# A change to a kernel

A Trainium2 kernel in Tile. Each change is traced through the code before it is run; then its result is given, and at the end why.

## The inputs

From the reference program:

~~~python
D_MODEL = 2048
BATCH = 1
SEQ = 256
DEPTH = 1
N_MEM = 256
N_MIXERS = 2
EXPAND = 2
INNER = EXPAND * D_MODEL
XA_HEADS = 4
XA_WIDTH = INNER // 4
XA_DIM = XA_WIDTH // XA_HEADS
MIX_WIDTH = INNER - XA_WIDTH
DN_HEAD_DIM = 128
DN_V_HEADS = MIX_WIDTH // DN_HEAD_DIM
DN_QK_HEADS = DN_V_HEADS // 2
DN_QK_WIDTH = DN_QK_HEADS * DN_HEAD_DIM
DN_CONV = 4
DN_CHUNK = 64
DN_MIX_COLS = 2 * DN_QK_WIDTH + MIX_WIDTH + 2 * DN_V_HEADS
DN_PROJ = DN_MIX_COLS + XA_WIDTH + INNER
SB_HEAD_DIM = 128
SB_HEADS = MIX_WIDTH // SB_HEAD_DIM
SB_BLOCK = 128
SB_MIX_COLS = 3 * MIX_WIDTH
SB_PROJ = SB_MIX_COLS + XA_WIDTH + INNER
EPS = 1e-6
D_MIX = D_MODEL
D_POOL = D_MIX // 2
POOL_WINDOWS = (2, 4, 8, 16)
N_POOL_GROUPS = len(POOL_WINDOWS)
POOL_GROUP = D_POOL // N_POOL_GROUPS
D_ATTN = D_MIX - D_POOL
N_HEADS = 8
HEAD_DIM = D_ATTN // N_HEADS
IDX_HEADS = 16
IDX_DIM = 64
INDEXER_SCALE = (IDX_HEADS * IDX_DIM) ** -0.5
MAX_TOPK = 256
Q_BLOCK = 128
N_BUCKETS = 32
MAX_DISTANCE = 128
def setup_inputs(seed=0):
    out = dict(first_inputs(seed))
    for name, value in second_inputs(seed + 1).items():
        if name != "x":
            out[name + "_2"] = value
    return out
def setup_inputs(seed=0):
    import zlib
    import numpy as np
    out = dict(_drawn_inputs(seed))
    spreads = {}
    factors = {'mem_norm_g': 8.0,
     'xa_q_norm_g': 8.0,
     'xa_k_norm_g': 8.0,
     'dn_out_norm_g': 3.756,
     'ln2_b_2': 2.79}
    for name, (base, spread) in spreads.items():
        noise = np.random.default_rng([zlib.crc32(name.encode()), seed]).standard_normal(out[name].shape)
        drawn = base * np.exp(spread * noise) if base else spread * noise
        out[name] = __import__('jax').numpy.asarray(drawn.astype(out[name].dtype))
    for name, factor in factors.items():
        out[name] = (out[name] * factor).astype(out[name].dtype)
    return out
~~~

## The kernel

This version passes the check below. Parts that the changes do not touch are left out, as marked.

~~~python
import math
from contextlib import ExitStack
import numpy as np
import concourse.bass as bass
import concourse.tile as tile
from concourse import mybir
from concourse._compat import with_exitstack
F32 = mybir.dt.float32
F32R = mybir.dt.float32r
U32 = mybir.dt.uint32
I32 = mybir.dt.int32
AF = mybir.ActivationFunctionType
OP = mybir.AluOpType
AX = mybir.AxisListType
PSUM = bass.MemoryType.PSUM
DRAM = bass.MemoryType.DRAM
D = 2048
T = 256
KT = D // 128
NQK = 12
NV = 24
XH = 4
NEG = -1e30
EPS = 1e-6
LN_EPS = 1e-5
ALPHA = 2.0 ** 0.25
GRP = 2
EARLY = 4
KO = list(range(24, 32)) + list(range(24))
FILL = {"x": [12], 0: [0], 1: [1], 2: [2], 3: [3], 4: [13], 5: [14], 6: [15], 9: [4], 10: [5], 11: [6, 7, 8, 9, 10, 11]}
class Stream:
    def __init__(self, nc, act, dve, pool, granules, raw_bufs, split_bufs):
        self.nc, self.act, self.dve, self.src = nc, act, dve, granules
        self.nl = self.ns = self.ng = 0
        self.raw, self.parts = {}, {}
        self.raw_slots = [(pool, f"wraw{n}") for n in range(raw_bufs)]
        self.split_slots = [(pool, f"{n}") for n in range(split_bufs)]
        self.extra, self.until = [], 0
    def lend(self, pool, until):
        n = len(self.raw_slots)
        assert n == len(self.split_slots)
        self.extra, self.until = [(pool, "x")], until // (n * n + n) * (n * n + n)
    def _slots(self, kind, n):
        return kind + self.extra if n < self.until else kind
    def _load(self):
        if self.nl < len(self.src):
            slots = self._slots(self.raw_slots, self.nl)
            pool, name = slots[self.nl % len(slots)]
            t = pool.tile([128, 1024], F32, name="wraw" + name)
            self.nc.sync.dma_start(out=t, in_=self.src[self.nl])
            self.raw[self.nl] = t
            self.nl += 1
    def _split(self):
        if self.ns < len(self.src):
            while self.nl < min(self.ns + len(self._slots(self.raw_slots, self.ns)), len(self.src)):
                self._load()
            r = self.raw.pop(self.ns)
            slots = self._slots(self.split_slots, self.ns)
            pool, name = slots[self.ns % len(slots)]
            h = pool.tile([128, 1024], F32R, name="wh" + name)
            l = pool.tile([128, 1024], F32R, name="wl" + name)
            self.act.activation(out=h, in_=r, func=AF.Copy)
            self.dve.follow("A")
            self.dve.tensor_tensor(out=l, in0=r, in1=h.bitcast(F32), op=OP.subtract)
            self.parts[self.ns] = (h, l)
            self.ns += 1
    def prime(self, n):
        while self.nl < n:
            self._load()
    def next(self):
        while self.ns < min(self.ng + len(self._slots(self.split_slots, self.ns)), len(self.src)):
            self._split()
        p = self.parts.pop(self.ng)
        self.ng += 1
        return p
class Paced:
    def __init__(self, engine, name, clk, price):
        self.engine, self.name, self.clk, self.price = engine, name, clk, price
    def follow(self, other):
        self.clk[self.name] = max(self.clk[self.name], self.clk[other] + 0.1)
    def __getattr__(self, op):
        f = getattr(self.engine, op)
        clk, name = self.clk, self.name
        def call(*a, **kw):
            if "out" in kw:
                clk[name] = max(clk[name], clk["P"]) + self.price(op, kw)
            return f(*a, **kw)
        return call
def _free(ap):
    return int(np.prod(ap.shape[1:]))
def _pe_price(op, kw):
    n = _free(kw["out"])
    return 0.43e-3 * n if kw.get("lhsT", kw["out"]).dtype == F32R else 1.7e-3 * n * (0.5 if op == "transpose" else 1.0)
@with_exitstack
def tile_blocks(ctx, tc, P, out, dbg=None, stop=None):
    nc = tc.nc
    clk = {e: 0.0 for e in "PAVG"}
    pe = Paced(nc.tensor, "P", clk, _pe_price)
    act = Paced(nc.scalar, "A", clk, lambda op, kw: 0.05 if op == "dma_start" else 0.22 + 0.75e-3 * _free(kw["out"]))
    dve = Paced(nc.vector, "V", clk, lambda op, kw: 0.16 + 1.04e-3 * max(
        _free(kw[n]) for n in ("out", "in_", "in_values") if n in kw))
    pool = Paced(nc.gpsimd, "G", clk, lambda op, kw: 1.0 if op == "dma_start" else 0.2 + 2.2e-3 * _free(kw["out"]))
    dbg = dbg or {}
    def ident_act(out, in_, scale=1.0, bias=0.0):
        act.activation(out=out, in_=in_, func=AF.Identity, scale=scale, bias=bias)
    def copy_act(out, in_):
        act.activation(out=out, in_=in_, func=AF.Copy)
    def tt(out, a, b, op):
        dve.tensor_tensor(out=out, in0=a, in1=b, op=op)
    def ts(out, a, s1, s2=None, op0=OP.mult, op1=OP.add):
        if s2 is None:
            dve.tensor_scalar(out=out, in0=a, scalar1=s1, scalar2=None, op0=op0)
        else:
            dve.tensor_scalar(out=out, in0=a, scalar1=s1, scalar2=s2, op0=op0, op1=op1)
    def stt(out, a, s, b, op0, op1, accum=None):
        if accum is None:
            dve.scalar_tensor_tensor(out=out, in0=a, scalar=s, in1=b, op0=op0, op1=op1)
        else:
            dve.scalar_tensor_tensor(out=out, in0=a, scalar=s, in1=b, op0=op0, op1=op1, accum_out=accum)
    ctx.enter_context(tc.manual_schedule())
    const = ctx.enter_context(tc.tile_pool(name="const", bufs=1))
    wpool = ctx.enter_context(tc.tile_pool(name="w", bufs=1))
    psp = ctx.enter_context(tc.tile_pool(name="psp", bufs=1, space=PSUM))
    dram = ctx.enter_context(tc.tile_pool(name="dram", bufs=1, space=DRAM))
# ... lines 125 to 128 left out
    def _take(side):
        s = free.pop(0)
        t = psp.tile([128, 512], F32, name=f"bank{s}")
        held[id(t)] = (s, side, t)
        side_held[0] += side
        return t
    def put(*ts_):
        for t in ts_:
            s, side, _ = held.pop(id(t))
            side_held[0] -= side
            free.append(s)
    def get(n=1):
        while side_held[0] + n > cap[0] or len(free) < n:
            yield
        b = [_take(1) for _ in range(n)]
        return b if n > 1 else b[0]
    def bank():
        n = 0
        while not free:
            pump()
            n += 1
            assert n < 1000
        return _take(0)
# ... lines 152 to 158 left out
    ident = const.tile([128, 128], F32, name="ident")
    pool.memset(ident, 0.0)
    pool.affine_select(out=ident, in_=ident, compare_op=OP.not_equal, fill=1.0, base=0,
                       pattern=[[-1, 128]], channel_multiplier=1)
    tri = const.tile([128, 128], F32, name="tri")
    pool.memset(tri, 1.0)
    pool.affine_select(out=tri, in_=tri, compare_op=OP.is_ge, fill=0.0, base=0,
                       pattern=[[1, 128]], channel_multiplier=-1)
    ones = const.tile([128, 128], F32, name="ones")
    pool.memset(ones, 1.0)
    def rsqrt_dve(y, z, wk):
        ts(wk.bitcast(U32), z.bitcast(U32), 1, None, op0=OP.logical_shift_right)
        ts(y.bitcast(I32), wk.bitcast(I32), -1.0, float(0x5F3759DF))
        for _ in range(3):
            tt(wk, z, y, OP.mult)
            stt(wk, wk, -0.5, y, OP.mult, OP.mult)
            stt(y, wk, 1.5, y, OP.add, OP.mult)
    sides = []
    mark = [0.0]
    def pump(n=1):
        for _ in range(n):
            if clk["P"] == mark[0]:
                clk["P"] += 0.4
            mark[0] = clk["P"]
            for g in list(sides):
                try:
                    next(g)
                except StopIteration:
                    sides.remove(g)
    def after(us):
        t = clk["P"] + us
        while clk["P"] < t:
            yield
    def on(engines="", lat=0.3):
        t = max([clk["P"]] + [clk[e] for e in engines]) + lat
        while clk["P"] < t:
            yield
    def spare(e, us):
        while clk[e] > clk["P"] + us:
            yield
    def wait(n):
        yield from after(n * 1.3)
    def drain(g=None):
        while (g in sides) if g is not None else sides:
            pump()
    def later(done, c, m, pt):
        yield from on()
        keep = done(c, m, pt)
        if hasattr(keep, "send"):
            keep = yield from keep
        if not keep:
            put(pt)
    def wstat(n, xh, xl, nk, done, side=1, pre=None):
        for c0 in range(0, n, 2):
            m = min(2, n - c0)
            pt = bank()
            for c in range(m):
                for g in range(nk // 8):
                    wh, wl = (t.rearrange("p (k e) -> p k e", e=128) for t in ws.next())
                    for k in range(8):
                        kk = g * 8 + k
                        if pre is not None and c0 + c == 0:
                            pre(kk)
                        for i, (a, b) in enumerate(((wh, xh), (wh, xl), (wl, xh))):
                            pe.matmul(out=pt[:, c * 256:(c + 1) * 256], lhsT=a[:, k, :], rhs=b[:, kk, :],
                                      start=(kk == 0 and i == 0), stop=(kk == nk - 1 and i == 2))
                        if k % 2 == 1:
                            pump(side)
            sides.append(later(done, c0, m, pt))
    def wide(n, xh, xl, nk, done, pre=None):
        for c in range(n):
            pts = [bank() for _ in range(4)]
            for kk in range(nk):
                wh, wl = ws.next()
                if pre is not None and c == 0:
                    pre(kk)
                for e in range(8):
                    o = pts[e // 2][:, e % 2 * 256:e % 2 * 256 + 256]
                    for i, (a, b) in enumerate(((wh, xh), (wh, xl), (wl, xh))):
                        pe.matmul(out=o, lhsT=a[:, e * 128:e * 128 + 128], rhs=b[:, kk, :],
                                  start=(kk == 0 and i == 0 and e % 2 == 0),
                                  stop=(kk == nk - 1 and i == 2 and e % 2 == 1))
                    if e % 2 == 1:
                        pump()
            for e in range(4):
                sides.append(later(done, c * 8 + e * 2, 2, pts[e]))
    def xstat(n, xh, xl, nk, done, side=1, pre=None):
        for c in range(n):
            pts = [bank(), bank()]
            for g in range(nk // 2):
                wh, wl = (t.rearrange("p (k e) -> p k e", e=512) for t in ws.next())
                for k in range(2):
# ... lines 251 to 253 left out
                    for m in range(2):
                        sl = slice(m * 128, m * 128 + 128)
                        for i, (a, b) in enumerate(((xh, wh), (xh, wl), (xl, wh))):
                            pe.matmul(out=pts[m], lhsT=a[:, kk, sl], rhs=b[:, k, :],
                                      start=(kk == 0 and i == 0), stop=(kk == nk - 1 and i == 2))
                    pump(side)
            for m in range(2):
                sides.append(later(done, c, m, pts[m]))
    hs = ExitStack()
    ctx.callback(hs.close)
    hp = hs.enter_context(tc.tile_pool(name="hp", bufs=1))
    hh = hp.tile([128, KT, T], F32R, name="hh")
    hl = hp.tile([128, KT, T], F32R, name="hl")
    wx = ExitStack()
    ctx.callback(wx.close)
    ws.lend(wx.enter_context(tc.tile_pool(name="wx", bufs=1)), start.get("w_q", len(granules)))
    b1 = ExitStack()
    ctx.callback(b1.close)
    p1 = b1.enter_context(tc.tile_pool(name="p1", bufs=1))
    y_t = p1.tile([128, 32, T], F32, name="y")
    ssx = p1.tile([128, 2, XH], F32, name="ssx")
    taps = p1.tile([128, 48, 4], F32, name="taps")
    gcols = p1.tile([128, 2 * KT + 5], F32, name="gcols")
    act.dma_start(out=gcols, in_=P["gcols"])
    og = gcols[:, 2 * KT:2 * KT + 1]
    copy_act(ones, ones)
    gqk = p1.tile([128, 2], F32, name="gqk")
    tt(gqk, gcols[:, 2 * KT + 1:2 * KT + 3], gcols[:, 2 * KT + 3:2 * KT + 5], OP.mult)
    pk = ExitStack()
    kvp = pk.enter_context(tc.tile_pool(name="kvp", bufs=1, side="right"))
    mh = kvp.tile([128, KT, T], F32R, name="mh")
    ml = kvp.tile([128, KT, T], F32R, name="ml")
# ... lines 286 to 289 left out
    ssm = kvp.tile([128, 2, 4], F32, name="ssm")
    zm = kvp.tile([128, 2], F32, name="zm")
    rsm = kvp.tile([128, 2], F32, name="rsm")
    wkm = kvp.tile([128, 2], F32, name="wkm")
    def split_mem(k):
        if k in (3, 7):
            act.dma_start(out=mraw[:, k + 5:k + 9, :], in_=P["memT"][:, k + 5:k + 9, :])
        if k < KT:
            g = gcols[:, KT + k:KT + k + 1]
            ident_act(mh[:, k, :], mraw[:, k, :], scale=g)
            dve.follow("A")
            stt(ml[:, k, :], mraw[:, k, :], g, mh[:, k, :].bitcast(F32), OP.mult, OP.subtract)
    state = {"gates": False, "kv": 0, "rsm": False, "h": 0, "prep": 0, "done": 0, "inv": 0, "merged": 0, "kvm": False, "ssx": 0, "xa": 0, "evac": 0}
    def prep_h():
        yield from after(14)
        mtok = [kvp.tile([128, D], F32, name="mtok", tag=("kTm", "xqT")[m]) for m in range(2)]
# ... lines 306 to 310 left out
        for m in range(2):
            for c in range(4):
                sl = mtok[m][:, c * 512:c * 512 + 512]
                act.activation(out=sl, in_=sl, func=AF.Square, accum_out=ssm[:, m, c:c + 1])
                yield from spare("A", 2)
        yield from on("A")
        dve.reduce_sum(out=zm, in_=ssm, axis=AX.X)
        ts(zm, zm, 1.0 / D, EPS)
        rsqrt_dve(rsm, zm, wkm)
        state["rsm"] = True
        sq = [kvp.tile([128, 4, T], F32, name="sq", bufs=2) for _ in range(2)]
# ... lines 322 to 329 left out
        yield from on("V", 2.5)
        ps = yield from get()
        pe.matmul(out=ps[:, :T], lhsT=ones, rhs=sq[0][:, 0, :], start=True, stop=True)
        yield from on()
        zz = kvp.tile([128, T], F32, name="zz")
        rx = kvp.tile([128, T], F32, name="rx")
        wkx = kvp.tile([128, T], F32, name="wkx")
# ... lines 337 to 348 left out
    ktok = kvp.tile([128, 2, 1024], F32, name="ktok")
    kTm = []
    vtok = kvp.tile([128, 2, 1024], F32, name="vtok")
    def kv_done(c, m, pt):
        while not state["rsm"]:
            yield
        yield from on("V")
        dst = ktok if c < 2 else vtok
        ident_act(dst[:, m, (c % 2) * 512:(c % 2) * 512 + 512], pt, scale=rsm[:, m:m + 1])
        if c == 1 and m == 1:
            sides.append(k_norm())
        state["kv"] += 1
    def k_norm():
        kTm.append(kvp.tile([128, 8, T], F32, name="kTm"))
        sqj = kvp.tile([128, 256], F32, name="sqj")
        ssk = kvp.tile([128, 2, XH], F32, name="ssk")
        rk = kvp.tile([128, 2, XH], F32, name="rk")
        wk = kvp.tile([128, 2, XH], F32, name="wk")
# ... lines 367 to 393 left out
    if stop == "kv":
        return
    def bc(ap, shape):
        return ap.to_broadcast(shape)
    gsm = {n: p1.tile([128, NV, 2], F32, name="g_" + n)
           for n in ("g", "beta", "gc", "E", "nE", "dec", "w0", "w1", "w2")}
    adt = p1.tile([128, 2, NV], F32, name="adt")
    act.dma_start(out=adt, in_=bass.AP(tensor=P["adt"].tensor, offset=P["adt"].offset,
                                       ap=[[0, 128], [NV, 2], [1, NV]]))
    gcd = dram.tile([NV * 2, 128], F32, name="gcd")
    def gates(abT):
        yield from on("A")
        ps = yield from get()
# ... lines 407 to 425 left out
        ps = yield from get()
# ... lines 427 to 437 left out
        gct = kvp.tile([48, 128], F32, name="gct")
# ... lines 439 to 444 left out
    def ab_done(c0, m, pt):
        abT = kvp.tile([48, T], F32, name="abT")
        copy_act(abT, pt[:48, :T])
        sides.append(gates(abT))
    def xq_ss(h, sq):
        yield from on("A")
        ps = yield from get()
        for t in range(2):
            for c in range(2):
                pe.matmul(out=ps[:, t:t + 1], lhsT=sq[:, c, t * 128:t * 128 + 128], rhs=ones[:, :1],
                          start=(c == 0), stop=(c == 1))
        yield from on()
        dve.tensor_copy(out=ssx[:, :, h], in_=ps[:, 0:2])
        put(ps)
        state["ssx"] += 1
    def xq_done(c0, m, pt):
        sq = p1.tile([128, 2, T], F32, name="xsq", bufs=2)
        act.activation(out=sq, in_=pt.rearrange("p (c t) -> p c t", c=2), func=AF.Square)
        for c in range(2):
            ident_act(xqT[:, c0 + c, :], pt[:, c * T:(c + 1) * T], scale=gqk[:, c:c + 1])
        sides.append(xq_ss(c0 // 2, sq))
    xdone = set()
    def zx_done(c0, m, pt):
        yv = y_t[:, 24 + c0:26 + c0, :]
        pv = pt.rearrange("p (c t) -> p c t", c=2)
        if c0 in xdone:
            z = p1.tile([128, 2, T], F32, name="xsq", bufs=2)
            act.activation(out=z, in_=pv, func=AF.Silu)
            tt(yv, yv, z, OP.mult)
        else:
            act.activation(out=yv, in_=pv, func=AF.Silu)
        xdone.add(c0)
    rqx = p1.tile([128, 2, XH], F32, name="rqx")
    zqx = p1.tile([128, 2, XH], F32, name="zqx")
    def cross_scale():
        while state["ssx"] < XH or not state["kvm"] or state["kv"] < 8:
            yield
        yield from on("AV")
        ts(ssx, ssx, 1.0 / 256, EPS)
        rsqrt_dve(rqx, ssx, zqx)
        ts(rqx, rqx, 1.0 / 16)
        state["rq"] = True
    def cross(lane):
        for h in range(lane, XH, 4):
# ... lines 489 to 497 left out
            mx = kvp.tile([128, 2], F32, name=f"mx{lane}")
            sm = kvp.tile([128, 2], F32, name=f"smx{lane}")
# ... lines 500 to 532 left out
    def need_h(k):
        while state["h"] <= k:
            pump()
    wide(1, hh, hl, KT, lambda c, m, pt: xq_done(c, m, pt), pre=need_h)
    xqT = kvp.tile([128, 8, T], F32, name="xqT")
# ... lines 538 to 543 left out
    NB = 8
    XD = 8.0
    WD, WA = 3, 2
    dn_stack = ExitStack()
    ctx.callback(dn_stack.close)
    dnp = dn_stack.enter_context(tc.tile_pool(name="dnp", bufs=1, side="right"))
    Xgs = [dnp.tile([128, 4 * GRP, 128], F32, name=f"Xg{n}") for n in range(2)]
    XTgs = [dnp.tile([128, 4 * GRP, 64], F32, name=f"XTg{n}") for n in range(2)]
# ... lines 552 to 554 left out
    HT = {}
    def conv(pt, ch, acc):
        for c in range(2):
            ident_act(acc[:, c, :], pt[:, c * T:(c + 1) * T], scale=taps[:, ch[c], 3:4])
        yield from on("A")
        for c in range(2):
            for s in (1, 2, 3):
                stt(acc[:, c, s:], pt[:, c * T:(c + 1) * T - s], taps[:, ch[c], 3 - s:4 - s], acc[:, c, s:],
                    OP.mult, OP.add)
            yield
        put(pt)
        yield from on("V")
    def head_done(i):
        def f(c0, m, pt):
            cv = dnp.tile([128, 2, T], F32, name="cv", bufs=3)
            if c0 == 0:
                HT[i] = {}
                def qk_side():
                    yield from conv(pt, (i, 12 + i), cv)
                    for t in range(2):
                        HT[i][t] = dnp.tile([128, 2, 128], F32, name=f"qk{t}", bufs=(2, NB)[t])
                        act.activation(out=HT[i][t], in_=cv[:, :, t * 128:t * 128 + 128], func=AF.Silu)
                sides.append(qk_side())
            else:
                HT[i]["vf"] = cv
                def v_side():
                    yield from conv(pt, (24 + 2 * i, 25 + 2 * i), cv)
                    act.activation(out=cv, in_=cv, func=AF.Silu)
                    yield from on("A")
                    state["evac"] = i + 1
                sides.append(v_side())
            return True
# ... lines 587 to 589 left out
    def z_done(i, pt):
# ... lines 591 to 593 left out
        pv = pt.rearrange("p (c t) -> p c t", c=2)
# ... lines 595 to 597 left out
        elif i in odone:
            z = p1.tile([128, 2, T], F32, name="xsq", bufs=2)
        else:
            while state["prep"] < NQK:
                yield
            z = dnp.tile([128, 2, T], F32, name="zl", tag="cv" if i >= NQK - 3 else "gr", bufs=3 if i >= NQK - 3 else 2)
        act.activation(out=z, in_=pv, func=AF.Silu)
        put(pt)
        while i not in odone:
# ... lines 607 to 610 left out
    M = 4 * GRP
    NP = 4 * M
    scr_l = dram.tile([NQK // GRP, M, 4, 32, 32], F32, name="scr_l")
    scr_x = dram.tile([NQK // GRP, M, 4, 8, 4, 32], F32, name="scr_x")
    def gate_rows(i):
        gr = dnp.tile([128, 4, 128], F32, name="gr", bufs=2)
        pool.dma_start(out=gr, in_=bass.AP(tensor=gcd.tensor, offset=gcd.offset + 4 * i * 128,
                                           ap=[[0, 128], [128, 4], [1, 128]]))
        return gr
    def preps():
# ... lines 621 to 623 left out
        for i in range(NQK):
# ... lines 625 to 632 left out
            sq = dnp.tile([128, T], F32, name="sqq", tag="scr")
# ... lines 634 to 645 left out
            sm = {n: dnp.tile([128, 2], F32, name="sm_" + n, bufs=NB) for n in ("zk", "r2", "sk", "wk", "eq")}
            junk = dnp.tile([128, 128], F32, name="junk", tag="scr")
# ... lines 648 to 654 left out
            s = dnp.tile([128, 2, 2], F32, name="s", bufs=NB)
            ds = dnp.tile([128, 2, 1], F32, name="ds", bufs=NB)
# ... lines 657 to 659 left out
            kt = dnp.tile([128, 128], F32, name="kt", bufs=NB)
# ... lines 661 to 676 left out
            lq = dnp.tile([128, 4, 2, 128], F32, name="lq", bufs=NB)
# ... lines 678 to 692 left out
    def inverts():
        for gi in range(NQK // GRP):
            while state["prep"] < (gi + 1) * GRP:
                yield
            Lb = dnp.tile([4 * NP, 32, 32], F32, name="Lb")
            for q in range(4):
                pool.dma_start(out=Lb[q * NP:(q + 1) * NP], in_=scr_l[gi].rearrange("m b j c -> (m b) j c"))
            X = dnp.tile([4 * NP, 8, 32], F32, name="Xs")
            pool.tensor_copy(out=X, in_=eye4)
            yield from on("G", 2.5)
            for j in range(31):
                n, w = j // 4 + 1, 31 - j
                tmp = dnp.tile([4 * NP, 128], F32, name="itmp")
# ... lines 706 to 726 left out
    def merges():
        for gi in range(NQK // GRP):
            while state["inv"] <= gi:
                yield
            yield from merge(gi)
            state["merged"] = gi + 1
    def recurs():
        for gi in range(NQK // GRP):
            while state["merged"] <= gi:
                yield
            for pr in range(0, GRP, 2):
                yield from pair(gi, pr)
    def merge(gi):
        Xg, XTg = Xgs[gi % 2], XTgs[gi % 2]
        heads = range(gi * GRP, gi * GRP + GRP)
        LQ = [HT[h]["lq"][:, a, 1, :] for h in heads for a in range(4)]
# ... lines 743 to 749 left out
        Cb = dnp.tile([128, M, 64], F32, name="Cb")
# ... lines 751 to 765 left out
        C2 = dnp.tile([128, M, 64], F32, name="Cb")
# ... lines 767 to 784 left out
    def pair(gi, pr):
        i0 = gi * GRP + pr
        hs = [HT[i0], HT[i0 + 1]]
        def X(a, v, t):
            return Xgs[gi % 2][:, 4 * (pr + a) + 2 * v + t, :]
        u0 = dnp.tile([128, 2, 2, 128], F32, name="u0", bufs=1)
        u0d = dnp.tile([128, 2, 2, 128], F32, name="u0d", bufs=1)
        S = dnp.tile([128, 2, 2, 128], F32, name="S", bufs=1)
        tq = dnp.tile([128, 2, 2, 128], F32, name="tq", bufs=1)
        ps = yield from get()
# ... lines 795 to 823 left out
        ps = yield from get()
# ... lines 825 to 843 left out
        sso = dnp.tile([128, 2, 4], F32, name="sso", bufs=1)
        rso = dnp.tile([128, 2, 4], F32, name="rso", bufs=1)
        wko = dnp.tile([128, 2, 4], F32, name="wko", bufs=1)
        jk = dnp.tile([128, 128], F32, name="jk", tag="scr")
# ... lines 848 to 878 left out
    eye4 = dnp.tile([4 * NP, 8, 32], F32, name="eye4")
# ... lines 880 to 892 left out
    def split_y(k, n):
        copy_act(n[0], y_t[:, KO[k], :])
        dve.follow("A")
        tt(n[1], y_t[:, KO[k], :], n[0].bitcast(F32), OP.subtract)
    pts = [[bank(), bank()] for _ in range(2)]
    def out_mm(c, k0, k1, yh, yl, pre=None):
        for k in range(k0, k1, 2):
            wh, wl = (t.rearrange("p (k e) -> p k e", e=512) for t in ws.next())
            for kk in range(2):
                if pre is not None:
                    pre(k + kk)
                for m in range(2):
                    sl = slice(m * 128, m * 128 + 128)
                    for i, (a, b) in enumerate(((yh, wh), (yh, wl), (yl, wh))):
                        pe.matmul(out=pts[c % 2][m], lhsT=a[:, k - k0 + kk, sl], rhs=b[:, kk, :],
                                  start=(k + kk == 0 and i == 0), stop=(k + kk == 31 and i == 2))
                pump()
# ... lines 910 to 921 left out
    p2 = p2s.enter_context(tc.tile_pool(name="p2", bufs=1, side="right"))
    x1s = ExitStack()
    ctx.callback(x1s.close)
    x1p = x1s.enter_context(tc.tile_pool(name="x1p", bufs=1))
    x1 = x1p.tile([128, 2, D], F32, name="x1")
    act.dma_start(out=x1, in_=P["x"].rearrange("m p d -> p m d"))
    yh = p2.tile([128, 16, T], F32R, name="yh")
    yl = p2.tile([128, 16, T], F32R, name="yl")
    gh = x1p.tile([128, KT, T], F32R, name="gh")
    gl = x1p.tile([128, KT, T], F32R, name="gl")
    def x1_done(c, m, pt):
        sl = x1[:, m, c * 512:c * 512 + 512]
        tt(sl, sl, pt, OP.add)
        if m == 1:
            sides.append(x1_t(c))
# ... lines 937 to 953 left out
    def need(k):
        while have[0] <= k:
            pump()
# ... lines 957 to 976 left out
    p3 = p3s.enter_context(tc.tile_pool(name="p3", bufs=1, side="right"))
    kiT = p3.tile([128, T], F32, name="kiT")
    wiT = p3.tile([16, T], F32, name="wiT")
    wi = p3.tile([128, 2, 16], F32, name="wi")
# ... lines 981 to 985 left out
    bias = p3.tile([128, 8, T], F32, name="bias")
    lmask = p3.tile([128, 128], F32, name="lmask")
    pool.memset(lmask, 0.0)
    pool.affine_select(out=lmask, in_=lmask, compare_op=OP.is_ge, fill=NEG, base=0,
                       pattern=[[-1, 128]], channel_multiplier=1)
    psc = p3.tile([128, 8], F32, name="psc")
    act.dma_start(out=psc, in_=P["pool_scale"])
    relb = p3.tile([32, 8], F32, name="relb")
    act.dma_start(out=relb, in_=P["rel_bias"])
    hot = p3.tile([32, 384], F32, name="hot", tag="pl", bufs=2)
    act.dma_start(out=hot, in_=P["bucket_hot"])
    inv = p3.tile([128, 16], F32, name="inv")
    pool.iota(inv, pattern=[[1, 16]], base=1, channel_multiplier=0, allow_small_or_imprecise_dtypes=True)
    bias_d = dram.tile([8, 128, 384], F32, name="bias_d")
    st2 = {"idx": False, "sel": [False, False], "qkv": False, "mixed": 0, "ready": [0] * 6}
    def bias_build():
        rb = p3.tile([32, 8, 128], F32, name="rb", tag="pT2")
        dve.tensor_copy(out=rb, in_=bc(relb[:, :, None], [32, 8, 128]))
        yield from on("V")
        for h in range(8):
# ... lines 1006 to 1008 left out
            bt = p1.tile([128, 384], F32, name="bt", tag="xsq", bufs=2)
# ... lines 1010 to 1018 left out
    def idx_done(c0, m, pt):
        c0 += 2
        if c0 < 10:
            copy_act(qiT[:, c0 - 2:c0, :], pt.rearrange("p (c t) -> p c t", c=2))
            if c0 == 8:
                sides.append(select(0))
                sides.append(select(1))
        elif c0 < 18:
            copy_act(qT[:, c0 - 10:c0 - 8, :], pt.rearrange("p (c t) -> p c t", c=2))
        else:
            copy_act(kT[:, c0 - 18:c0 - 16, :], pt.rearrange("p (c t) -> p c t", c=2))
    def ki_done(c0, m, pt):
        copy_act(kiT, pt[:, :T])
        copy_act(wiT, pt[64:80, :T])
        pool.dma_start(out=kiT[64:128, :], in_=kiT[:64, :])
        sides.append(wi_t())
    def wi_t():
        yield from on("A")
        ps = yield from get()
        for t in range(2):
            pe.transpose(out=ps[:, t * 16:t * 16 + 16], in_=wiT[:16, t * 128:t * 128 + 128], identity=ident[:16, :16])
        yield
        ts(wi, ps[:, :32].rearrange("p (t h) -> p t h", t=2), 1.0 / 32)
        put(ps)
        st2["idx"] = True
    SEL = {}
    def select(t):
# ... lines 1046 to 1049 left out
        sc = p3.tile([128, T], F32, name=f"sc{t}")[:, :ns]
        for hp in range(0, 8, 2):
# ... lines 1052 to 1059 left out
            for e in range(2):
                rl = p1.tile([128, 2, T], F32, name="rl", tag="xsq", bufs=2)
# ... lines 1062 to 1077 left out
        m8 = p3.tile([128, 8], F32, name="m8", bufs=2)
# ... lines 1079 to 1086 left out
    def attend(t):
        while t not in SEL or not st2["qkv"]:
# ... lines 1089 to 1092 left out
        L = p3.tile([128, 8, T], F32, name="lg")[:, :, :ns]
# ... lines 1094 to 1103 left out
        mx = p3.tile([128, 8], F32, name="mx8")
        sm = p3.tile([128, 8], F32, name="sm8")
# ... lines 1106 to 1116 left out
        for h4 in range(0, 8, 4):
            pT = p3.tile([128, 4, 2, 128], F32, name="pT2")
# ... lines 1119 to 1138 left out
    def v_done(c, m, pt):
        copy_act(vtk[:, m, c * 512:c * 512 + 512], pt)
        st2["qkv"] = c == 1 and m == 1
    PADW = 16
    pads = [p3.tile([128, 2, PADW + T], F32, name=f"pad{n}") for n in range(3)]
    for n in range(3):
        pool.memset(pads[n], 0.0)
    def pool_done(c0, m, pt):
# ... lines 1147 to 1149 left out
        pw = p3.tile([128, 2, 256], F32, name="pw", bufs=2)
        pool.dma_start(out=pw, in_=P["pool_w"][g])
        R = pads[0]
# ... lines 1153 to 1159 left out
        pl = p3.tile([128, 2, T], F32, name="pl", bufs=2)
# ... lines 1161 to 1167 left out
        ps = yield from get()
# ... lines 1169 to 1186 left out
    def attend_all():
        yield from attend(0)
        yield from attend(1)
# ... lines 1190 to 1196 left out
    lncol = p1.tile([128, 2 * KT], F32, name="lncol", tag="gcols")
    act.dma_start(out=lncol, in_=P["ln1cols"])
    n_d = dram.tile([2, 128, D], F32, name="n_d")
    bst = p1.tile([128, 2, 4, 6], F32, name="bst", tag="taps")
    mv = p3.tile([128, 2, 2], F32, name="mv")
    rs1 = p3.tile([128, 2, 1], F32, name="rs1")
    wk1 = p3.tile([128, 2, 1], F32, name="wk1")
    nm1 = p3.tile([128, 2, 1], F32, name="nm1")
    def o2_done(c, m, pt):
        sl = x1[:, m, c * 512:c * 512 + 512]
        stt(sl, sl, ALPHA, pt, OP.mult, OP.add)
        dve.bn_stats(out=bst[:, m, c, :], in_=sl)
    def need_mix(k):
        while not st2["ready"][k // 2 if k < 8 else 2 + k // 4]:
            pump()
    xstat(4, mxh, mxl, KT, o2_done, pre=need_mix)
    drain()
    for m in range(2):
        dve.bn_aggr(out=mv[:, m, :], in_=bst[:, m])
    ts(mv[:, :, 1:2], mv[:, :, 1:2], LN_EPS, None, op0=OP.add)
    rsqrt_dve(rs1, mv[:, :, 1:2], wk1)
    stt(nm1, mv[:, :, 0:1], -1.0, rs1, OP.mult, OP.mult)
    for c in range(4):
        for m in range(2):
            sl = x1[:, m, c * 512:c * 512 + 512]
            ident_act(sl, sl, scale=rs1[:, m, :], bias=nm1[:, m, :])
    for m in range(2):
        pool.dma_start(out=n_d[m], in_=x1[:, m, :])
    def ln_t(k2):
        if k2 >= 8:
            return
        ps = bank()
# ... lines 1229 to 1233 left out
        hf = p3.tile([128, 2, T], F32, name="pl", bufs=2)
        for a in range(2):
            k = 2 * k2 + a
            sl = ps[:, a * 256:a * 256 + 256]
            ts(hf[:, a, :], sl, lncol[:, k:k + 1], lncol[:, KT + k:KT + k + 1])
        copy_act(hh[:, 2 * k2:2 * k2 + 2, :], hf)
        tt(hl[:, 2 * k2:2 * k2 + 2, :], hf, hh[:, 2 * k2:2 * k2 + 2, :].bitcast(F32), OP.subtract)
        put(ps)
    for k2 in range(2):
# ... lines 1243 to 1254 left out
    gp = gs.enter_context(tc.tile_pool(name="gp", bufs=1, side="right"))
    G = gp.tile([128, 128, T], F32, name="G")
    rs_ = ExitStack()
    ctx.callback(rs_.close)
    rp = rs_.enter_context(tc.tile_pool(name="rp", bufs=1, side="right"))
    pickT = rp.tile([128, 3, T], F32, name="pickT")
    iof = rp.tile([128, 128], F32, name="iof")
    pool.iota(iof, pattern=[[1, 128]], base=0, channel_multiplier=0, allow_small_or_imprecise_dtypes=True)
    def carve(b0, shape, dt=F32):
        n = int(np.prod(shape))
        v = G[:, b0:, :].rearrange("p b t -> p (b t)")[:, :n]
        if dt != F32:
            v = v.bitcast(dt)
        if len(shape) > 1:
            names = "abcde"[:len(shape)]
            v = v.rearrange("p (%s) -> p %s" % (" ".join(names), " ".join(names)),
                            **{names[j]: shape[j] for j in range(1, len(shape))})
        return v
# ... lines 1273 to 1285 left out
    act.dma_start(out=sk, in_=P["sk"])
    st4 = {"q": 0, "t0": 0, "ib": 0}
    def q_done(c0, m, pt):
        copy_act(qp[:, c0:c0 + 2, :], pt.rearrange("p (c t) -> p c t", c=2))
        st4["q"] = c0 // 2 + 1
    def top16(v, ix, src, work):
        dve.max(out=v[:, 0:8], in_=src)
        dve.max_index(out=ix[:, 0:8], in_max=v[:, 0:8], in_values=src)
        dve.match_replace(out=work, in_to_replace=v[:, 0:8], in_values=src, imm_value=-3e38)
        dve.max(out=v[:, 8:16], in_=work)
        dve.max_index(out=ix[:, 8:16], in_max=v[:, 8:16], in_values=work)
    SV = 3
    def route():
        for h in range(8):
            while st4["q"] <= h:
                yield
            ps = yield from get()
            for t in range(2):
                for f in range(2):
                    pe.matmul(out=ps[:, (2 * t + f) * 128:(2 * t + f) * 128 + 128],
                              lhsT=qp[:, 2 * h + f, t * 128:t * 128 + 128], rhs=sk[:, f, :], start=True, stop=True)
            yield
            s = ssb[h % 2]
            copy_act(s, ps.rearrange("p (t f k) -> p t f k", t=2, f=2))
            put(ps)
            yield from on("A")
            for t in range(2):
                for f in range(2):
                    top16(vals[:, t, h, f, :], idxs[:, t, h, f, :], s[:, t, f, :], wrk[:, :128])
                    yield from spare("V", SV)
                tt(cand, bc(vals[:, t, h, 0, :, None], [128, 16, 16]), bc(vals[:, t, h, 1, None, :], [128, 16, 16]), OP.add)
                top16(best[:, t, h, :], pos[:, t, h, :], cand.rearrange("p a b -> p (a b)"), wrk)
                yield from spare("V", SV)
        dve.tensor_copy(out=idf, in_=idxs)
        sm = rp.tile([128, 2, 8], F32, name="smg")
        for t in range(2):
            tt(pk[:, t, 2, :].rearrange("p (h r) -> p h r", h=8), best[:, t], bc(best[:, t, :, 0:1], [128, 8, 16]), OP.subtract)
        act.activation(out=pk[:, :, 2, :], in_=pk[:, :, 2, :], func=AF.Exp)
        pf = pos.rearrange("p t h r -> p t (h r)")
        ts(pab[:, 1].bitcast(U32), pf, 15, None, op0=OP.bitwise_and)
        ts(pf, pf, 4, None, op0=OP.logical_shift_right)
        dve.tensor_copy(out=pab[:, 0], in_=pf)
        yield
        dve.reduce_sum(out=sm, in_=pk[:, :, 2, :].rearrange("p t (h r) -> p t h r", h=8), axis=AX.X)
        dve.reciprocal(out=sm, in_=sm)
        dve.tensor_copy(out=pab[:, 1], in_=pab[:, 1].bitcast(U32))
        for t in range(2):
            g = pk[:, t, 2, :].rearrange("p (h r) -> p h r", h=8)
            tt(g, g, bc(sm[:, t, :, None], [128, 8, 16]), OP.mult)
        yield
        eq4 = eq.rearrange("p (h r) a -> p h r a", h=8)
        for t in range(2):
            for f in range(2):
                tt(eq, bc(iof[:, None, :16], [128, 128, 16]), bc(pab[:, f, t, :, None], [128, 128, 16]), OP.is_equal)
                yield from spare("V", SV)
                tt(eq4, eq4, bc(idf[:, t, :, f, None, :], [128, 8, 16, 16]), OP.mult)
                yield from spare("V", SV)
                dve.reduce_sum(out=pk[:, t, f, :], in_=eq, axis=AX.X)
                yield from spare("V", SV)
        for t in range(2):
            ps = yield from get()
            for j in range(3):
                pe.transpose(out=ps[:, j * 128:j * 128 + 128], in_=pk[:, t, j, :], identity=ident)
            yield
            copy_act(pickT[:, :, t * 128:t * 128 + 128], ps[:, :384].rearrange("p (j t) -> p j t", j=3))
            put(ps)
        yield
        sides.append(gate())
    def gate():
        st4["on"] = True
        for t0 in range(0, T, 4):
            yield from spare("V", SV)
            oj = rp.tile([128, 4, 128], F32, name="oj")
            oi = rp.tile([128, 4, 128], F32, name="oi")
            tt(oj, bc(iof[:, None, :], [128, 4, 128]), bc(pickT[:, 1, t0:t0 + 4, None], [128, 4, 128]), OP.is_equal)
            for a in range(4):
                t = t0 + a
                ts(oi[:, a, :], iof, pickT[:, 0, t:t + 1], pickT[:, 2, t:t + 1], op0=OP.is_equal, op1=OP.mult)
            yield from on("V")
            ps = yield from get()
            for a in range(4):
                pe.matmul(out=ps[:, a * 128:a * 128 + 128], lhsT=oj[:, a, :], rhs=oi[:, a, :], start=True, stop=True)
            yield from on()
            w = ps.rearrange("p (t i) -> p i t", t=4)
            ib = st4["ib"]
            if ib < 128:
                copy_act(G[:, ib:, t0:t0 + 4], w[:, ib:, :])
            if ib:
                g = G[:, :ib, t0:t0 + 4]
                tt(g, w[:, :ib, :], g, OP.mult)
            put(ps)
            st4["t0"] = t0 + 4
    def u_done(c0, m, pt):
        t0 = st4["t0"]
        assert c0 < 82 or "on" in st4
        pv = pt.rearrange("p (c t) -> p c t", c=2)
        g = G[:, c0:c0 + 2, :]
        if t0 == 0:
            act.activation(out=g, in_=pv, func=AF.Gelu)
        else:
            gt = rp.tile([128, 2, T], F32, name="gt")
            act.activation(out=gt, in_=pv, func=AF.Gelu)
            tt(g[:, :, :t0], g[:, :, :t0], gt[:, :, :t0], OP.mult)
            if t0 < T:
                dve.tensor_copy(out=g[:, :, t0:], in_=gt[:, :, t0:])
        st4["ib"] = c0 + 2
    sides.append(route())
    wide(1, hh, hl, KT, lambda c, m, pt: q_done(c + 8, m, pt))
    if stop == "route":
        drain()
        return
    wstat(128, hh, hl, KT, u_done)
    drain()
    rs_.close()
    hs.close()
    ep = ctx.enter_context(tc.tile_pool(name="ep", bufs=1, side="right"))
    vp = ctx.enter_context(tc.tile_pool(name="vp", bufs=1))
    hres = vp.tile([128, 2, D], F32, name="hres")
    row = [vp.tile([128, D], F32, name=f"row{n}") for n in range(2)]
    bst2 = vp.tile([128, 2, 4, 6], F32, name="bst2")
    mv2 = vp.tile([128, 2, 2], F32, name="mv2")
    rs2 = vp.tile([128, 2, 1], F32, name="rs2")
    wk2 = vp.tile([128, 2, 1], F32, name="wk2")
    nm2 = vp.tile([128, 2, 1], F32, name="nm2")
    st5 = {"res": False}
    def residual():
# ... lines 1412 to 1414 left out
        def rowload(src, n):
            pool.dma_start(out=row[n], in_=bass.AP(tensor=P[src].tensor, offset=P[src].offset + n * D, ap=[[0, 128], [1, D]]))
# ... lines 1417 to 1419 left out
        for m in range(2):
            for c in range(4):
                sl = slice(c * 512, c * 512 + 512)
                tt(hres[:, m, sl], hres[:, m, sl], row[0][:, sl], OP.mult)
                yield from spare("V", 3)
                tt(hres[:, m, sl], hres[:, m, sl], row[1][:, sl], OP.add)
                yield from spare("V", 3)
        rowload("ln2rows", 0)
        rowload("ln2rows", 1)
        st5["res"] = True
    def v_sum(n, m, pt):
        if "ffn" in dbg:
            fd = vp.tile([128, 512], F32, name="fd")
            copy_act(fd, pt)
            pool.dma_start(out=dbg["ffn"][:, m, n * 512:n * 512 + 512], in_=fd)
        sl = hres[:, m, n * 512:n * 512 + 512]
        stt(sl, sl, ALPHA, pt, OP.mult, OP.add)
        dve.bn_stats(out=bst2[:, m, n, :], in_=sl)
    HS = {}
    def split_h(i):
        i = i % 128
        a = ep.tile([128, T], F32R, name="eh", bufs=4)
        b = ep.tile([128, T], F32R, name="el", bufs=4)
        copy_act(a, G[:, i, :])
        tt(b, G[:, i, :], a.bitcast(F32), OP.subtract)
        HS[i] = (a, b)
    def v_mm(i, m, acc, e, w):
        for j, (a, b) in enumerate(((e[0], w[0]), (e[0], w[1]), (e[1], w[0]))):
            for n in range(2):
                pe.matmul(out=acc[m][n], lhsT=a[:, m * 128:m * 128 + 128], rhs=b[:, n * 512:n * 512 + 512],
                          start=(i == 0 and j == 0), stop=(i == 127 and j == 2))
    split_h(0)
    split_h(1)
    sides.append(residual())
    for half in range(2):
        acc = [[bank() for _ in range(2)] for _ in range(2)]
        last = []
        for i in range(128):
            if half == 0 or i < 126:
                split_h(i + 2)
            e, w = HS.pop(i), ws.next()
            v_mm(i, 0, acc, e, w)
            if half == 1 and i >= 125:
# ... lines 1463 to 1496 left out
def _wstat(w):
    k, n = w.shape
    return np.ascontiguousarray(
        w.reshape(k // 1024, 8, 128, n // 128, 128).transpose(3, 0, 2, 1, 4)).reshape(-1, 128, 1024)
def _xstat(w):
    k, n = w.shape
    return np.ascontiguousarray(
        w.reshape(k // 256, 2, 128, n // 512, 512).transpose(3, 0, 2, 1, 4)).reshape(-1, 128, 1024)
def _wide(w):
    k, n = w.shape
    return np.ascontiguousarray(w.reshape(k // 128, 128, n // 1024, 1024).transpose(2, 0, 1, 3)).reshape(-1, 128, 1024)
def _cols(v):
    return v.reshape(-1, 128).T
def _featmajor(a):
    return np.ascontiguousarray(a.T.reshape(-1, 128, a.shape[0]).transpose(1, 0, 2))
def _padded(w, n):
    return np.concatenate([w, np.zeros((w.shape[0], n - w.shape[1]), w.dtype)], axis=1)
# ... lines 1514 to 1563 left out
_IN = ("x", "xT", "mem", "memT", "gcols", "taps", "adt", "pool_w", "pool_scale", "rel_bias", "bucket_hot",
       "ln1cols", "ln1rows", "sk", "ln2rows", "w_kv", "w_dn", "w_out", "w_in2", "w_out2", "w_q", "w_u", "w_v")
def kernel(**inputs):
# ... lines 1567 to 1571 left out
    for name in _IN:
        a = packed[name]
        arrays[f"in_{name}"] = a
        aps[name] = nc.dram_tensor(f"in_{name}", a.shape, mybir.dt.from_np(a.dtype), kind="ExternalInput").ap()
    out = nc.dram_tensor("out", (1, T, D), F32, kind="ExternalOutput").ap()
# ... lines 1577 to 1581 left out
~~~

## The check

Each version is built for the chip and then run in the instruction-level simulator with its race detector on. The run must end, and the outputs must be finite and agree with the reference within bounds. A version can fail by a data race, a semaphore race, a deadlock, NaN or inf, wrong values, a read of memory that it has not written, or a refusal by the build. The simulator fills memory that was never written with NaN and refuses most reads of bytes that still belong to an earlier tile. Tile gives a tile its slot at its first write; tiles of one tag take their slots in the order in which the code first writes them, while other ready work may be reordered; a deadlock over slots is found when the kernel is built.

## Change 1, to the kernel above

~~~diff
--- before.py
+++ after.py
@@ -7,6 +7,7 @@
 from concourse._compat import with_exitstack
 F32 = mybir.dt.float32
 F32R = mybir.dt.float32r
+BF16 = mybir.dt.bfloat16
 U32 = mybir.dt.uint32
 I32 = mybir.dt.int32
 AF = mybir.ActivationFunctionType
@@ -160,12 +161,6 @@
     pool.memset(ident, 0.0)
     pool.affine_select(out=ident, in_=ident, compare_op=OP.not_equal, fill=1.0, base=0,
                        pattern=[[-1, 128]], channel_multiplier=1)
-    tri = const.tile([128, 128], F32, name="tri")
-    pool.memset(tri, 1.0)
-    pool.affine_select(out=tri, in_=tri, compare_op=OP.is_ge, fill=0.0, base=0,
-                       pattern=[[1, 128]], channel_multiplier=-1)
-    ones = const.tile([128, 128], F32, name="ones")
-    pool.memset(ones, 1.0)
     def rsqrt_dve(y, z, wk):
         ts(wk.bitcast(U32), z.bitcast(U32), 1, None, op0=OP.logical_shift_right)
         ts(y.bitcast(I32), wk.bitcast(I32), -1.0, float(0x5F3759DF))
@@ -270,6 +265,12 @@
     b1 = ExitStack()
     ctx.callback(b1.close)
     p1 = b1.enter_context(tc.tile_pool(name="p1", bufs=1))
+    tri = p1.tile([128, 128], F32, name="tri")
+    pool.memset(tri, 1.0)
+    pool.affine_select(out=tri, in_=tri, compare_op=OP.is_ge, fill=0.0, base=0,
+                       pattern=[[1, 128]], channel_multiplier=-1)
+    ones = p1.tile([128, 128], F32, name="ones")
+    pool.memset(ones, 1.0)
     y_t = p1.tile([128, 32, T], F32, name="y")
     ssx = p1.tile([128, 2, XH], F32, name="ssx")
     taps = p1.tile([128, 48, 4], F32, name="taps")
@@ -1257,8 +1258,9 @@
     rs_ = ExitStack()
     ctx.callback(rs_.close)
     rp = rs_.enter_context(tc.tile_pool(name="rp", bufs=1, side="right"))
-    pickT = rp.tile([128, 3, T], F32, name="pickT")
-    iof = rp.tile([128, 128], F32, name="iof")
+    pickT = rp.tile([128, 2, T], BF16, name="pickT")
+    iof = rp.tile([128, 128], BF16, name="iof")
+    ghl = rp.tile([128, 2, T], F32R, name="ghl")
     pool.iota(iof, pattern=[[1, 128]], base=0, channel_multiplier=0, allow_small_or_imprecise_dtypes=True)
     def carve(b0, shape, dt=F32):
         n = int(np.prod(shape))
@@ -1295,6 +1297,7 @@
         dve.max(out=v[:, 8:16], in_=work)
         dve.max_index(out=ix[:, 8:16], in_max=v[:, 8:16], in_values=work)
     SV = 3
+    TICK = 1.9
     def route():
         for h in range(8):
             while st4["q"] <= h:
@@ -1347,34 +1350,74 @@
             for j in range(3):
                 pe.transpose(out=ps[:, j * 128:j * 128 + 128], in_=pk[:, t, j, :], identity=ident)
             yield
-            copy_act(pickT[:, :, t * 128:t * 128 + 128], ps[:, :384].rearrange("p (j t) -> p j t", j=3))
+            sl = slice(t * 128, t * 128 + 128)
+            copy_act(pickT[:, :, sl], ps[:, :256].rearrange("p (j t) -> p j t", j=2))
+            copy_act(ghl[:, 0, sl], ps[:, 256:384])
+            dve.follow("A")
+            tt(ghl[:, 1, sl], ps[:, 256:384], ghl[:, 0, sl].bitcast(F32), OP.subtract)
             put(ps)
         yield
         sides.append(gate())
     def gate():
         st4["on"] = True
-        for t0 in range(0, T, 4):
-            yield from spare("V", SV)
-            oj = rp.tile([128, 4, 128], F32, name="oj")
-            oi = rp.tile([128, 4, 128], F32, name="oi")
-            tt(oj, bc(iof[:, None, :], [128, 4, 128]), bc(pickT[:, 1, t0:t0 + 4, None], [128, 4, 128]), OP.is_equal)
-            for a in range(4):
-                t = t0 + a
-                ts(oi[:, a, :], iof, pickT[:, 0, t:t + 1], pickT[:, 2, t:t + 1], op0=OP.is_equal, op1=OP.mult)
-            yield from on("V")
+        GT.append(clk["P"])
+        ohs, sums = {}, {}
+        def one_hots(t0):
+            oi = rp.tile([128, 2, 128], BF16, name="oi", bufs=2)
+            oj = rp.tile([128, 2, 128], F32R, name="oj", bufs=2)
+            sl = slice(t0, t0 + 2)
+            tt(oi, bc(iof[:, None, :], [128, 2, 128]), bc(pickT[:, 0, sl, None], [128, 2, 128]), OP.is_equal)
+            tt(oj, bc(iof[:, None, :], [128, 2, 128]), bc(pickT[:, 1, sl, None], [128, 2, 128]), OP.is_equal)
+            ohs[t0] = oi, oj
+        def gated(t0):
+            og2 = rp.tile([128, 2, 2, 128], F32R, name="og2")
+            for a in range(2):
+                for p in range(2):
+                    act.activation(out=og2[:, a, p, :], in_=ohs[t0][0][:, a, :], func=AF.Copy,
+                                   scale=ghl[:, p, t0 + a:t0 + a + 1].bitcast(F32))
+            ohs[t0] += (og2,)
+        def into(t0):
+            ps, w, wg = sums.pop(t0)
+            ib = st4["ib"]
+            sl = slice(t0, t0 + 2)
+            if ib < 128:
+                tt(G[:, ib:, sl], wg[:, ib:], w[:, 1, ib:], OP.add)
+            if ib:
+                tt(wg[:, :ib], wg[:, :ib], w[:, 1, :ib], OP.add)
+                tt(G[:, :ib, sl], G[:, :ib, sl], wg[:, :ib], OP.mult)
+            put(ps)
+            st4["t0"] = t0 + 2
+        one_hots(0)
+        one_hots(2)
+        yield from on("V")
+        gated(0)
+        ready = clk["A"], clk["V"]
+        for t0 in range(0, T, 2):
+            while clk["P"] < max(ready) - 0.4:
+                yield
+            t = clk["P"]
             ps = yield from get()
-            for a in range(4):
-                pe.matmul(out=ps[:, a * 128:a * 128 + 128], lhsT=oj[:, a, :], rhs=oi[:, a, :], start=True, stop=True)
+            _, oj, og2 = ohs.pop(t0)
+            for a in range(2):
+                pe.matmul(out=ps[:, a * 256:a * 256 + 256], lhsT=oj[:, a, :],
+                          rhs=og2[:, a].rearrange("p h i -> p (h i)"), start=True, stop=True)
+            if t0:
+                into(t0 - 2)
             yield from on()
-            w = ps.rearrange("p (t i) -> p i t", t=4)
-            ib = st4["ib"]
-            if ib < 128:
-                copy_act(G[:, ib:, t0:t0 + 4], w[:, ib:, :])
-            if ib:
-                g = G[:, :ib, t0:t0 + 4]
-                tt(g, w[:, :ib, :], g, OP.mult)
-            put(ps)
-            st4["t0"] = t0 + 4
+            w = ps.rearrange("p (t h i) -> p h i t", t=2, h=2)
+            wg = rp.tile([128, 128, 2], F32, name="wg", bufs=2)
+            if t0 + 2 < T:
+                gated(t0 + 2)
+                ra = clk["A"]
+            copy_act(wg, w[:, 0])
+            sums[t0] = ps, w, wg
+            if t0 + 4 < T:
+                one_hots(t0 + 4)
+            ready = ra, clk["V"]
+            while clk["P"] < t + TICK:
+                yield
+        into(T - 2)
+        GT.append(clk["P"])
     def u_done(c0, m, pt):
         t0 = st4["t0"]
         assert c0 < 82 or "on" in st4
@@ -1383,18 +1426,21 @@
         if t0 == 0:
             act.activation(out=g, in_=pv, func=AF.Gelu)
         else:
-            gt = rp.tile([128, 2, T], F32, name="gt")
-            act.activation(out=gt, in_=pv, func=AF.Gelu)
-            tt(g[:, :, :t0], g[:, :, :t0], gt[:, :, :t0], OP.mult)
-            if t0 < T:
-                dve.tensor_copy(out=g[:, :, t0:], in_=gt[:, :, t0:])
+            for c in range(2):
+                gt = rp.tile([128, T], F32, name="gt")
+                act.activation(out=gt, in_=pv[:, c, :], func=AF.Gelu)
+                tt(g[:, c, :t0], g[:, c, :t0], gt[:, :t0], OP.mult)
+                if t0 < T:
+                    dve.tensor_copy(out=g[:, c, t0:], in_=gt[:, t0:])
         st4["ib"] = c0 + 2
     sides.append(route())
     wide(1, hh, hl, KT, lambda c, m, pt: q_done(c + 8, m, pt))
     if stop == "route":
         drain()
         return
+    GT = [clk["P"]]
     wstat(128, hh, hl, KT, u_done)
+    print("GT", GT, clk)
     drain()
     rs_.close()
     hs.close()
~~~

### Trace

1. The hunks in order.
- `BF16` is defined.
- `tri` and `ones` leave pool `const` and are created in `p1`, with the same memsets.
- `pickT` becomes `[128, 2, T]` BF16, `iof` becomes BF16, and `ghl` `[128, 2, T]` F32R is new in `rp`.
- `TICK = 1.9` paces the side generator only.
- The tail of `route` copies two transposed blocks into `pickT` and splits the gate block into `ghl[:, 0]` and `ghl[:, 1]`.
- `gate` is rewritten for two tokens per trip. Tags: `oi` (BF16, bufs 2), `oj` (F32R, bufs 2), `og2` (F32R, 1 slot), `wg` (F32, bufs 2). A bank is held for one extra trip.
- `u_done` uses a `[128, T]` `gt` per column.
- `GT` and a `print` are added.

2. Are `tri` and `ones` read after `p1` closes? The printed readers of `ones` (`copy_act(ones, ones)`, `prep_h`, `xq_ss`) follow the new memset and sit in block 1. `p1` is still open at `lncol` and `bst`. From `route` onward the printed code uses only `ident`, which stays in `const`. The readers of `tri` and the close of `b1` are left out. The total space during block 1 is unchanged.

3. Space in `rp`, in bytes per partition. Before: pickT 3072, iof 512, smg 64, oj 2048, oi 2048, gt 2048, total 9792. After: pickT 1024, iof 256, ghl 2048, smg 64, oi 2×512, oj 2×1024, og2 2048, wg 2×1024, gt 1024, total 11584. The growth is 1792 bytes. Moving `tri` and `ones` gives back 1024 if `p1` is closed by then. The full sum cannot be formed, because lines 1243–1254 are left out. A net growth of about 768 bytes against an unknown margin remains open.

4. Is BF16 exact for the indices? `iof` holds 0..127. `pickT` holds key indices from `max_index` over 128 values, so also 0..127. All are exact in bf16. The comparison of `iof[:, :16]` with the fp32 `pab` mixes dtypes. The Trainium skill, "VectorE: DVE Perf Modes", gives fp32 as the internal compute type, so equality holds.

5. The `route` tail. `ps[:, :256]` holds j = 0, 1 and `ps[:, 256:384]` holds j = 2, all written by the three transposes. ScalarE writes `ghl[:, 0, sl]`. The DVE `tt` then reads it, so it is ordered after that copy by data, and it has one PSUM input only. The ScalarE copy into `pickT` reads the same bank. The Trainium skill, "PSUM — Partial Sum Buffer", counts read against read as a collision. All three accesses are to the tile `ps`, whose cross-engine pairs Tile serialises per bank. Trips t = 0 and 1 cover columns 0..255 before `gate` is appended.

6. Values. `oi[p, a, i]` is 1 where i equals pick 0, and `oj[p, a, j]` is 1 where j equals pick 1. `og2[:, a, p, :] = oi * ghl[:, p, t]`. The matmul for token a gives `ps[j, a*256 + h*128 + i]`, so `"p (t h i) -> p h i t"` matches. `wg` is the h = 0 half as `[128, i, t]`, and `w[:, 1]` is the low half. Their sum is the old product with gate hi + lo. `og2` is either 0 or a value already rounded to F32R, so its write loses nothing. `oj` holds 0 or 1.

7. Operand legality. Both matmul operands are F32R and written as F32R by their producers (`tt` into `oj`, `activation` into `og2`). The output is 256 columns within one bank. The scale is a `[128, 1]` pointer viewed as F32, on a BF16 input, with `func=AF.Copy`. The kernel uses `Identity` for its other copies with a pointer scale. The Trainium skill, "ScalarE activation tables: per-element evaluation and per-set limits", says Copy gets special operand handling, without saying what it refuses. No bias is passed here, and no printed line shows a refusal. This stays an open risk. So does the BF16 `iota`, which carries `allow_small_or_imprecise_dtypes=True`.

8. Slots, run by hand.
- Prologue: oi0, oj0, oi2 and oj2 fill both slots of each tag. `gated(0)` writes og2(0).
- Trip 0: the matmuls read oj0 and og2(0). `gated(2)` takes the single `og2` slot, whose readers are those matmuls, already traced. wg0 is written. `one_hots(4)` takes the slots of oi0 (read by `gated(0)`) and oj0 (read by the trip-0 matmuls).
- Trip 2: matmuls, then `into(0)` reads wg0, `gated(4)`, wg2, `one_hots(6)`.
- Trip 4: `into(2)` runs, and wg4 reuses the slot of wg0, released by `into(0)` one trip earlier.
- Trip 252: `gated(254)` runs, and `256 < T` is false, so there are no further one-hots.
- Trip 254: neither branch runs, `ra` keeps its old value, and `into(254)` follows the loop.
Every slot wait points to instructions traced earlier, so no cycle forms.

9. Banks. At trip t0 ≥ 2, `get()` is called while the bank of t0−2 is still held, so `gate` needs two side banks. This needs `cap[0] >= 2`, and `cap` is set in lines left out. `bank()` takes with side 0, so `u_done` banks do not count against the cap. With 8 banks, two for `gate` and a few for `wstat`, `free` refills through `later`. Each matmul has `start=True, stop=True` on its own half. The second start clears bits, not data, so the first half survives. ScalarE reads h = 0 and DVE later reads h = 1. The DVE instruction also reads `wg`, which orders it after the ScalarE copy.

10. Does `G` stay consistent between `into` and `u_done`? `into` has no yield. It reads `ib` and sets `t0` in one step. `u_done` has no yield either.
- Rows below `ib`: `u_done` saw `t0` at or below this token and stored Gelu there, either the whole row or through `tensor_copy` on `t0:`. `into` multiplies it.
- Rows from `ib`: `into` writes the weight. A later `u_done` sees `t0` past the token and multiplies `:t0`.
- Delaying `into` by one trip keeps this, since `st4["t0"]` moves only in `into`.
- With `t0 == T` the copy is skipped, and with `ib == 128` the first branch is skipped.
The in-place `wg[:, :ib]` update is disjoint from `wg[:, ib:]`.

11. The carved buffers. They live in high rows of `G`, guarded by `c0 < 82 or "on" in st4`. `pickT` and `ghl` are separate tiles written before `gate`, so `into` overwriting those rows harms nothing. The clock change in `route` is two small instructions per `t` at its end, so the assert should still hold.

12. `gt` has one slot. For c = 0 it is written and read before c = 1 writes it, all in trace order. `GT` is bound before `wstat`. `gate` starts only after `route` ends. `route` needs `st4["q"]` = 8, which comes from the `later` generators appended at the end of `wide`, so `gate` runs after the binding. The pacing loops end because `pump` advances `clk["P"]`.

13. Weighing. No printed line gives a race, an unwritten read or a wrong value. The open risks are the pointer scale on `Copy`, the space margin, the BF16 `iota`, `cap`, and the `c0 < 82` assert. The riskiest new access is the DVE read of `w[:, 1]` from a bank held across a trip. It is closed by `put(ps)` standing inside `into` after the reads, and by the dependency on `wg`. The forecast is a pass.

Verdict before the run: it passes the check (chance of passing: 62 in 100).

### Result

The version passed the check.

## Why change 1 passed

A near version was refused by the build:

~~~text
AssertionError: tensor_tensor: in0 and in1 cannot both be in PSUM; an instruction reads at most one non-scalar input from PSUM (copy one to SBUF first)
  line 185, in pump: next(g)
  line 1385, in gate: tt(G[:, ib:, ta:ta + 2], w[:, 0, ib:, :], w[:, 1, ib:, :], OP.add)
  line 109, in tt: dve.tensor_tensor(out=out, in0=a, in1=b, op=op)
  line 87, in call: return f(*a, **kw)
~~~

From that version to this one (the hunks that bear on the fault; 7 others are left out):

~~~diff
--- before.py
+++ after.py
@@ -1349,5 +1351,9 @@
                 pe.transpose(out=ps[:, j * 128:j * 128 + 128], in_=pk[:, t, j, :], identity=ident)
             yield
-            copy_act(pickT[:, :, t * 128:t * 128 + 128], ps[:, :384].rearrange("p (j t) -> p j t", j=3))
+            sl = slice(t * 128, t * 128 + 128)
+            copy_act(pickT[:, :, sl], ps[:, :256].rearrange("p (j t) -> p j t", j=2))
+            copy_act(ghl[:, 0, sl], ps[:, 256:384])
+            dve.follow("A")
+            tt(ghl[:, 1, sl], ps[:, 256:384], ghl[:, 0, sl].bitcast(F32), OP.subtract)
             put(ps)
         yield
@@ -1355,40 +1361,62 @@
     def gate():
         st4["on"] = True
-        copy_act(ghl[:, 0, :], pickT[:, 2, :])
-        yield from on("A")
-        tt(ghl[:, 1, :], pickT[:, 2, :], ghl[:, 0, :].bitcast(F32), OP.subtract)
-        for t0 in range(0, T, 4):
-            yield from spare("V", SV)
-            oj = rp.tile([128, 4, 128], F32R, name="oj")
-            oi = rp.tile([128, 4, 128], F32, name="oi")
-            wg = rp.tile([128, 128, 4], F32, name="wg")
-            og2 = rp.tile([128, 4, 2, 128], F32R, name="og2")
-            tt(oi, bc(iof[:, None, :], [128, 4, 128]), bc(pickT[:, 0, t0:t0 + 4, None], [128, 4, 128]), OP.is_equal)
-            tt(oj, bc(iof[:, None, :], [128, 4, 128]), bc(pickT[:, 1, t0:t0 + 4, None], [128, 4, 128]), OP.is_equal)
-            yield from on("V")
-            for a in range(4):
+        GT.append(clk["P"])
+        ohs, sums = {}, {}
+        def one_hots(t0):
+            oi = rp.tile([128, 2, 128], BF16, name="oi", bufs=2)
+            oj = rp.tile([128, 2, 128], F32R, name="oj", bufs=2)
+            sl = slice(t0, t0 + 2)
+            tt(oi, bc(iof[:, None, :], [128, 2, 128]), bc(pickT[:, 0, sl, None], [128, 2, 128]), OP.is_equal)
+            tt(oj, bc(iof[:, None, :], [128, 2, 128]), bc(pickT[:, 1, sl, None], [128, 2, 128]), OP.is_equal)
+            ohs[t0] = oi, oj
+        def gated(t0):
+            og2 = rp.tile([128, 2, 2, 128], F32R, name="og2")
+            for a in range(2):
                 for p in range(2):
-                    act.activation(out=og2[:, a, p, :], in_=oi[:, a, :], func=AF.Copy,
+                    act.activation(out=og2[:, a, p, :], in_=ohs[t0][0][:, a, :], func=AF.Copy,
                                    scale=ghl[:, p, t0 + a:t0 + a + 1].bitcast(F32))
-                    yield from spare("A", 2)
-            yield from on("A")
-            ps = yield from get(2)
-            for a in range(4):
-                pe.matmul(out=ps[a // 2][:, a % 2 * 256:a % 2 * 256 + 256], lhsT=oj[:, a, :],
+            ohs[t0] += (og2,)
+        def into(t0):
+            ps, w, wg = sums.pop(t0)
+            ib = st4["ib"]
+            sl = slice(t0, t0 + 2)
+            if ib < 128:
+                tt(G[:, ib:, sl], wg[:, ib:], w[:, 1, ib:], OP.add)
+            if ib:
+                tt(wg[:, :ib], wg[:, :ib], w[:, 1, :ib], OP.add)
+                tt(G[:, :ib, sl], G[:, :ib, sl], wg[:, :ib], OP.mult)
+            put(ps)
+            st4["t0"] = t0 + 2
+        one_hots(0)
+        one_hots(2)
+        yield from on("V")
+        gated(0)
+        ready = clk["A"], clk["V"]
+        for t0 in range(0, T, 2):
+            while clk["P"] < max(ready) - 0.4:
+                yield
+            t = clk["P"]
+            ps = yield from get()
+            _, oj, og2 = ohs.pop(t0)
+            for a in range(2):
+                pe.matmul(out=ps[:, a * 256:a * 256 + 256], lhsT=oj[:, a, :],
                           rhs=og2[:, a].rearrange("p h i -> p (h i)"), start=True, stop=True)
+            if t0:
+                into(t0 - 2)
             yield from on()
-            ib = st4["ib"]
-            for b in range(2):
-                w = ps[b].rearrange("p (t h i) -> p h i t", t=2, h=2)
-                ta = t0 + 2 * b
-                if ib < 128:
-                    tt(G[:, ib:, ta:ta + 2], w[:, 0, ib:, :], w[:, 1, ib:, :], OP.add)
-                if ib:
-                    tt(wg[:, :ib, 2 * b:2 * b + 2], w[:, 0, :ib, :], w[:, 1, :ib, :], OP.add)
-            if ib:
-                g = G[:, :ib, t0:t0 + 4]
-                tt(g, g, wg[:, :ib, :], OP.mult)
-            put(*ps)
-            st4["t0"] = t0 + 4
+            w = ps.rearrange("p (t h i) -> p h i t", t=2, h=2)
+            wg = rp.tile([128, 128, 2], F32, name="wg", bufs=2)
+            if t0 + 2 < T:
+                gated(t0 + 2)
+                ra = clk["A"]
+            copy_act(wg, w[:, 0])
+            sums[t0] = ps, w, wg
+            if t0 + 4 < T:
+                one_hots(t0 + 4)
+            ready = ra, clk["V"]
+            while clk["P"] < t + TICK:
+                yield
+        into(T - 2)
+        GT.append(clk["P"])
     def u_done(c0, m, pt):
         t0 = st4["t0"]
~~~

The change splits each gate weight into a high and a low part, so one matmul per token leaves two halves in one PSUM bank: `w = ps.rearrange("p (t h i) -> p h i t", t=2, h=2)`. Adding those halves is where it could most easily have broken. The near version added them straight from the bank, `tt(G[:, ib:, ta:ta + 2], w[:, 0, ib:, :], w[:, 1, ib:, :], OP.add)`, and the build refused it: "in0 and in1 cannot both be in PSUM".

The rule comes from that message: one non-scalar PSUM input per instruction. On trn2 VectorE reads a second PSUM tensor input as zeros with no error, so the low half would be lost (not run).

The line that keeps it right is `copy_act(wg, w[:, 0])`. It moves the high half to the SBUF tile `wg`. Both adds in `into` then take `wg` and `w[:, 1, ...]`, one PSUM input each, and the multiply reads only `G` and `wg`. The split in `route`, `tt(ghl[:, 1, sl], ps[:, 256:384], ...)`, also has one PSUM input.

The bank lives one trip longer, and `put(ps)` stands inside `into`, after its last read. The pass is a simulator result and settles nothing about the chip.

The trace in hindsight. The space sums recount to 9792, 11584 and a growth of 1792 bytes. Steps 8 to 10 decided the forecast: slots, banks and the handover of `G`. The one-PSUM-input rule was tested only in step 5, for `route`; for `into`, steps 9 and 13 treat `wg` as an ordering, not as what makes the adds legal.

The result settles the pointer scale on `AF.Copy`, the BF16 `iota`, the space margin, `cap`, and the `c0 < 82` assert, for the build and the simulator. Steps 2, 3, 9 and 11 rested on left-out lines, and "should still hold" in step 11 was a guess.

To carry over. When a change leaves two partial results in PSUM and combines them on VectorE, count the PSUM tensor inputs of every such instruction: at most one is allowed, so a `tensor_tensor` that adds the two parts to each other needs one of them copied to SBUF first. Where the bank is then held into the next trip, check that its release follows the last read.
